# Probability-times-value accumulation for mixers A and B: block order and the PSUM start flags

A Trainium2 kernel in Tile, reviewed for correctness before it was run.

## The reference

~~~python
import jax, jax.numpy as jnp
from jax import lax
import numpy as np
D_MODEL = 1024
BATCH = 1
SEQ = 1024
DEPTH = 2
CTX_LEN = 256
GRID_W = 64
HEAD_DIM = 64
A_HEADS = 4
A_KV_HEADS = 2
A_WINDOW = 128
A_BLOCK = 128
B_HEADS = 4
B_WIN_H = 8
B_WIN_W = 16
C_HEADS = 4
C_Q_RANK = 256
C_KV_RANK = 128
C_NOPE = 64
C_ROPE = 32
C_V = 64
C_BLOCK = 128
D_GROUPS = 4
D_CHUNK = 128
A_W = A_HEADS * HEAD_DIM
A_KV_W = A_KV_HEADS * HEAD_DIM
B_W = B_HEADS * HEAD_DIM
C_W = C_HEADS * C_V
D_WIDTH = D_GROUPS * HEAD_DIM
MIX_W = A_W + B_W + C_W + D_WIDTH
IN_SIZES = (A_KV_W, A_KV_W, B_W, B_W, C_KV_RANK, C_ROPE, A_W, B_W, C_Q_RANK, D_WIDTH, D_WIDTH)
KV_COLS = 2 * A_KV_W + 2 * B_W + C_KV_RANK + C_ROPE
IN_W = KV_COLS + A_W + B_W + C_Q_RANK + 2 * D_WIDTH
FF_HIDDEN = -(-8 * D_MODEL // (3 * 256)) * 256
ROPE_BASE = 10000.0
LN_EPS = 1e-6
NEG_INF = -1e30
DN_ALPHA = (2 * DEPTH) ** 0.25
DN_BETA = (8 * DEPTH) ** -0.25
kernel_name = "hybrid_parallel_group_diffusion_trunk"
def _layer_norm(x, g, b):
    xf = x.astype(jnp.float32)
    xc = xf - jnp.mean(xf, -1, keepdims=True)
    var = jnp.mean(xc * xc, -1, keepdims=True)
    return (xc * lax.rsqrt(var + LN_EPS) * g.astype(jnp.float32) + b.astype(jnp.float32)).astype(x.dtype)
def _rms_norm(x, g):
    xf = x.astype(jnp.float32)
    return (xf * lax.rsqrt(jnp.mean(xf * xf, -1, keepdims=True) + LN_EPS) * g.astype(jnp.float32)).astype(x.dtype)
def _rope_1d(x, pos):
    d = x.shape[-1]
    inv = ROPE_BASE ** (-jnp.arange(0, d, 2, dtype=jnp.float32) / d)
    ang = pos.astype(jnp.float32)[:, None] * inv[None, :]
    cos = jnp.cos(ang)[None, :, None, :]
    sin = jnp.sin(ang)[None, :, None, :]
    x1, x2 = jnp.split(x.astype(jnp.float32), 2, axis=-1)
    return jnp.concatenate([x1 * cos - x2 * sin, x1 * sin + x2 * cos], -1).astype(x.dtype)
def _axial_rope(x, rows, cols):
    half = x.shape[-1] // 2
    return jnp.concatenate([_rope_1d(x[..., :half], rows), _rope_1d(x[..., half:], cols)], -1)
def _heads(t, n, d=HEAD_DIM):
    return t.reshape(t.shape[:-1] + (n, d))
def _dense_attn(q, k, v, scale):
    s = jnp.einsum('bqhd,bkhd->bhqk', q, k).astype(jnp.float32) * scale
    p = jax.nn.softmax(s, axis=-1).astype(v.dtype)
    return jnp.einsum('bhqk,bkhd->bqhd', p, v)
def _mixer_a(q, k, v, kc, vc, qc, sink, rows, cols):
    bsz, seq = q.shape[:2]
    nctx = kc.shape[1]
    grp = A_HEADS // A_KV_HEADS
    nb = seq // A_BLOCK
    nl = 3 * A_BLOCK
    scale = HEAD_DIM ** -0.5
    q = _axial_rope(q, rows, cols)
    k = _axial_rope(k, rows, cols)
    qb = q.reshape(bsz, nb, A_BLOCK, A_KV_HEADS, grp, HEAD_DIM)
    def band(t):
        tp = jnp.pad(t, ((0, 0), (A_BLOCK, A_BLOCK), (0, 0), (0, 0))).reshape(bsz, nb + 2, A_BLOCK, A_KV_HEADS, HEAD_DIM)
        return jnp.concatenate([tp[:, :-2], tp[:, 1:-1], tp[:, 2:]], axis=2)
    kb, vb = band(k), band(v)
    qpos = jnp.arange(seq).reshape(nb, A_BLOCK)
    kpos = (jnp.arange(nb)[:, None] - 1) * A_BLOCK + jnp.arange(nl)[None, :]
    valid = ((jnp.abs(qpos[:, :, None] - kpos[:, None, :]) <= A_WINDOW)
             & (kpos[:, None, :] >= 0) & (kpos[:, None, :] < seq))
    s_loc = jnp.einsum('bnqhgd,bnkhd->bnhgqk', qb, kb).astype(jnp.float32) * scale
    s_loc = jnp.where(valid[None, :, None, None], s_loc, NEG_INF)
    s_ctx = jnp.einsum('bnqhgd,bkhd->bnhgqk', qb, kc).astype(jnp.float32) * scale
    sink_f = sink.astype(jnp.float32).reshape(A_KV_HEADS, grp, 1, 1)
    s_sink = jnp.broadcast_to(sink_f, s_ctx.shape[:-1] + (1,))
    p = jax.nn.softmax(jnp.concatenate([s_loc, s_ctx, s_sink], -1), axis=-1).astype(v.dtype)
    o = (jnp.einsum('bnhgqk,bnkhd->bnqhgd', p[..., :nl], vb)
         + jnp.einsum('bnhgqk,bkhd->bnqhgd', p[..., nl:nl + nctx], vc))
    y = o.reshape(bsz, seq, A_W)
    if qc is None:
        return y, None
    qcg = qc.reshape(bsz, nctx, A_KV_HEADS, grp, HEAD_DIM)
    sc = jnp.einsum('bqhgd,bkhd->bhgqk', qcg, kc).astype(jnp.float32) * scale
    pc = jax.nn.softmax(jnp.concatenate([sc, jnp.broadcast_to(sink_f, sc.shape[:-1] + (1,))], -1), axis=-1)
    yc = jnp.einsum('bhgqk,bkhd->bqhgd', pc[..., :nctx].astype(v.dtype), vc).reshape(bsz, nctx, A_W)
    return y, yc
def _mixer_b(q, k, v, kc, vc, qc, rpb):
    bsz, seq = q.shape[:2]
    n_rows = seq // GRID_W
    wh = min(B_WIN_H, n_rows)
    scale = HEAD_DIM ** -0.5
    qg = q.reshape(bsz, n_rows, GRID_W, B_HEADS, HEAD_DIM)
    kg = k.reshape(bsz, n_rows, GRID_W, B_HEADS, HEAD_DIM)
    vg = v.reshape(bsz, n_rows, GRID_W, B_HEADS, HEAD_DIM)
    r = jnp.arange(n_rows)
    r_start = jnp.clip(r - wh // 2, 0, n_rows - wh)
    row_idx = r_start[:, None] + jnp.arange(wh)[None, :]
    kn = kg[:, row_idx]
    vn = vg[:, row_idx]
    cidx = jnp.arange(GRID_W)
    c_start = jnp.clip(cidx - B_WIN_W // 2, 0, GRID_W - B_WIN_W)
    col_ok = (cidx[None, :] >= c_start[:, None]) & (cidx[None, :] < c_start[:, None] + B_WIN_W)
    dr_i = row_idx - r[:, None] + (B_WIN_H - 1)
    dc_i = jnp.clip(cidx[None, :] - cidx[:, None] + (B_WIN_W - 1), 0, 2 * B_WIN_W - 2)
    bias = rpb.astype(jnp.float32)[:, dr_i[:, None, :, None], dc_i[None, :, None, :]]
    bias = jnp.transpose(bias, (1, 0, 2, 3, 4))
    s = jnp.einsum('brqhd,brjkhd->brhqjk', qg, kn).astype(jnp.float32) * scale + bias[None]
    s = jnp.where(col_ok[:, None, :], s, NEG_INF).reshape(bsz, n_rows, B_HEADS, GRID_W, wh * GRID_W)
    s_ctx = jnp.einsum('brqhd,bkhd->brhqk', qg, kc).astype(jnp.float32) * scale
    p = jax.nn.softmax(jnp.concatenate([s, s_ctx], -1), axis=-1).astype(v.dtype)
    p_loc = p[..., :wh * GRID_W].reshape(bsz, n_rows, B_HEADS, GRID_W, wh, GRID_W)
    o = (jnp.einsum('brhqjk,brjkhd->brqhd', p_loc, vn)
         + jnp.einsum('brhqk,bkhd->brqhd', p[..., wh * GRID_W:], vc))
    y = o.reshape(bsz, seq, B_W)
    if qc is None:
        return y, None
    yc = _dense_attn(qc, kc, vc, scale).reshape(bsz, kc.shape[1], B_W)
    return y, yc
def _mixer_c(cq, ckv, kr, ckv_c, kr_c, cq_c, q_norm, kv_norm, w_uq, w_ukv, rows, cols):
    bsz, seq = cq.shape[:2]
    nctx = ckv_c.shape[1]
    scale = (C_NOPE + C_ROPE) ** -0.5
    def queries(t):
        qh = (_rms_norm(t, q_norm) @ w_uq).reshape(t.shape[:2] + (C_HEADS, C_NOPE + C_ROPE))
        return qh[..., :C_NOPE], qh[..., C_NOPE:]
    def keys_values(t, rk):
        kv = (_rms_norm(t, kv_norm) @ w_ukv).reshape(t.shape[:2] + (C_HEADS, C_NOPE + C_V))
        rk_h = jnp.broadcast_to(rk[:, :, None, :], rk.shape[:2] + (C_HEADS, C_ROPE))
        return jnp.concatenate([kv[..., :C_NOPE], rk_h], -1), kv[..., C_NOPE:]
    k_lat, v_lat = keys_values(ckv, _axial_rope(kr[:, :, None, :], rows, cols)[:, :, 0])
    k_ctx, v_ctx = keys_values(ckv_c, kr_c)
    k_all = jnp.concatenate([k_ctx, k_lat], axis=1)
    v_all = jnp.concatenate([v_ctx, v_lat], axis=1)
    qn, qr = queries(cq)
    q = jnp.concatenate([qn, _axial_rope(qr, rows, cols)], -1)
    nb = seq // C_BLOCK
    qb = jnp.moveaxis(q.reshape(bsz, nb, C_BLOCK, C_HEADS, C_NOPE + C_ROPE), 1, 0)
    o = lax.map(lambda qblk: _dense_attn(qblk, k_all, v_all, scale), qb)
    y = jnp.moveaxis(o, 0, 1).reshape(bsz, seq, C_W)
    if cq_c is None:
        return y, None
    qnc, qrc = queries(cq_c)
    yc = _dense_attn(jnp.concatenate([qnc, qrc], -1), k_ctx, v_ctx, scale).reshape(bsz, nctx, C_W)
    return y, yc
def _mixer_d(du, dv, ln_g, ln_b, ws, bs):
    bsz, length = du.shape[:2]
    nc = length // D_CHUNK
    u = jax.nn.gelu(du)
    v = _layer_norm(jax.nn.gelu(dv), ln_g, ln_b)
    vc = v.reshape(bsz, nc, D_CHUNK, D_GROUPS, HEAD_DIM)
    mixed = jnp.einsum('gts,bcsgd->bctgd', ws, vc) + bs.T[:, :, None]
    return u * mixed.reshape(bsz, length, D_WIDTH)
def _swiglu(h, w_gu, w_down):
    g, u = jnp.split(h @ w_gu, 2, axis=-1)
    return (jax.nn.silu(g) * u) @ w_down
def setup_inputs(seed: int = 0) -> dict:
    key = jax.random.key(seed)
    ks = jax.random.split(key, 24)
    def nrm(k, shape, s):
        return jax.random.normal(k, shape, jnp.float32) * s
    L = DEPTH
    return {
        "x": nrm(ks[0], (BATCH, SEQ, D_MODEL), 1.0),
        "c": nrm(ks[1], (BATCH, D_MODEL), 1.0),
        "ctx": nrm(ks[2], (BATCH, CTX_LEN, D_MODEL), 1.0),
        "c_ctx": nrm(ks[3], (D_MODEL,), 1.0),
        "w_mod": nrm(ks[4], (L, D_MODEL, 6 * D_MODEL), 0.5 * D_MODEL ** -0.5),
        "b_mod": nrm(ks[5], (L, 6 * D_MODEL), 0.02),
        "w_in": nrm(ks[6], (L, D_MODEL, IN_W), D_MODEL ** -0.5),
        "a_sink": nrm(ks[7], (L, A_HEADS), 0.5),
        "b_rpb": nrm(ks[8], (L, B_HEADS, 2 * B_WIN_H - 1, 2 * B_WIN_W - 1), 0.2),
        "c_q_norm": 1.0 + nrm(ks[9], (L, C_Q_RANK), 0.02),
        "c_kv_norm": 1.0 + nrm(ks[10], (L, C_KV_RANK), 0.02),
        "c_w_uq": nrm(ks[11], (L, C_Q_RANK, C_HEADS * (C_NOPE + C_ROPE)), C_Q_RANK ** -0.5),
        "c_w_ukv": nrm(ks[12], (L, C_KV_RANK, C_HEADS * (C_NOPE + C_V)), C_KV_RANK ** -0.5),
        "d_ln_g": 1.0 + nrm(ks[13], (L, D_WIDTH), 0.02),
        "d_ln_b": nrm(ks[14], (L, D_WIDTH), 0.02),
        "d_ws": nrm(ks[15], (L, D_GROUPS, D_CHUNK, D_CHUNK), D_CHUNK ** -0.5),
        "d_bs": 1.0 + nrm(ks[16], (L, D_GROUPS, D_CHUNK), 0.02),
        "w_out": nrm(ks[17], (L, MIX_W, D_MODEL), DN_BETA * MIX_W ** -0.5),
        "ln1_g": 1.0 + nrm(ks[18], (L, D_MODEL), 0.02),
        "ln1_b": nrm(ks[19], (L, D_MODEL), 0.02),
        "w_gu": nrm(ks[20], (L, D_MODEL, 2 * FF_HIDDEN), D_MODEL ** -0.5),
        "w_down": nrm(ks[21], (L, FF_HIDDEN, D_MODEL), DN_BETA * FF_HIDDEN ** -0.5),
        "ln2_g": 1.0 + nrm(ks[22], (L, D_MODEL), 0.02),
        "ln2_b": nrm(ks[23], (L, D_MODEL), 0.02),
    }
def reference(x, c, ctx, c_ctx, w_mod, b_mod, w_in, a_sink, b_rpb, c_q_norm, c_kv_norm, c_w_uq, c_w_ukv,
              d_ln_g, d_ln_b, d_ws, d_bs, w_out, ln1_g, ln1_b, w_gu, w_down, ln2_g, ln2_b):
    seq = x.shape[1]
    t = jnp.arange(seq)
    rows, cols = t // GRID_W, t % GRID_W
    split_at = np.cumsum(IN_SIZES)[:-1].tolist()
    s_c = jax.nn.silu(c)
    s_cc = jax.nn.silu(c_ctx)
    for l in range(DEPTH):
        last = l == DEPTH - 1
        m = jnp.split((s_c @ w_mod[l] + b_mod[l])[:, None, :], 6, axis=-1)
        mc = jnp.split(s_cc @ w_mod[l] + b_mod[l], 6, axis=-1)
        h = x * (1 + m[1]) + m[0]
        hc = ctx * (1 + mc[1]) + mc[0]
        ak, av, bk, bv, cckv, ckr, aq, bq, ccq, du, dv = jnp.split(h @ w_in[l], split_at, axis=-1)
        if last:
            akc, avc, bkc, bvc, cckvc, ckrc = jnp.split(hc @ w_in[l][:, :KV_COLS], split_at[:5], axis=-1)
            aqc = bqc = ccqc = None
        else:
            akc, avc, bkc, bvc, cckvc, ckrc, aqc, bqc, ccqc, duc, dvc = jnp.split(hc @ w_in[l], split_at, axis=-1)
            aqc, bqc = _heads(aqc, A_HEADS), _heads(bqc, B_HEADS)
        ya, yac = _mixer_a(_heads(aq, A_HEADS), _heads(ak, A_KV_HEADS), _heads(av, A_KV_HEADS),
                           _heads(akc, A_KV_HEADS), _heads(avc, A_KV_HEADS), aqc, a_sink[l], rows, cols)
        yb, ybc = _mixer_b(_heads(bq, B_HEADS), _heads(bk, B_HEADS), _heads(bv, B_HEADS),
                           _heads(bkc, B_HEADS), _heads(bvc, B_HEADS), bqc, b_rpb[l])
        yc, ycc = _mixer_c(ccq, cckv, ckr, cckvc, ckrc, ccqc, c_q_norm[l], c_kv_norm[l],
                           c_w_uq[l], c_w_ukv[l], rows, cols)
        yd = _mixer_d(du, dv, d_ln_g[l], d_ln_b[l], d_ws[l], d_bs[l])
        y = jnp.concatenate([ya, yb, yc, yd], axis=-1) @ w_out[l]
        x = _layer_norm(DN_ALPHA * x + m[2] * y, ln1_g[l], ln1_b[l])
        x = _layer_norm(DN_ALPHA * x + m[5] * _swiglu(x * (1 + m[4]) + m[3], w_gu[l], w_down[l]),
                        ln2_g[l], ln2_b[l])
        if not last:
            ydc = _mixer_d(duc, dvc, d_ln_g[l], d_ln_b[l], d_ws[l], d_bs[l])
            y_ctx = jnp.concatenate([yac, ybc, ycc, ydc], axis=-1) @ w_out[l]
            ctx = _layer_norm(DN_ALPHA * ctx + mc[2] * y_ctx, ln1_g[l], ln1_b[l])
            ctx = _layer_norm(DN_ALPHA * ctx + mc[5] * _swiglu(ctx * (1 + mc[4]) + mc[3], w_gu[l], w_down[l]),
                              ln2_g[l], ln2_b[l])
    return x
_drawn_inputs = setup_inputs
def setup_inputs(seed=0):
    import zlib
    import numpy as np
    out = dict(_drawn_inputs(seed))
    spreads = {}
    factors = {'ctx': 6.819,
     'c_ctx': 2.953,
     'b_mod': 5.426,
     'a_sink': 200.0,
     'b_rpb': 64.0,
     'c_q_norm': 8.0,
     'c_kv_norm': 8.0,
     'c_w_uq': 8.0,
     'c_w_ukv': 2.855,
     'd_ln_g': 8.0,
     'd_ln_b': 8.0,
     'd_bs': 8.0}
    for name, (base, spread) in spreads.items():
        noise = np.random.default_rng([zlib.crc32(name.encode()), seed]).standard_normal(out[name].shape)
        drawn = base * np.exp(spread * noise) if base else spread * noise
        out[name] = __import__('jax').numpy.asarray(drawn.astype(out[name].dtype))
    for name, factor in factors.items():
        out[name] = (out[name] * factor).astype(out[name].dtype)
    return out
~~~

## The kernel before

This version passed the check below.

Parts that the change does not touch are left out, as marked.

~~~python
from contextlib import ExitStack, nullcontext
import numpy as np
import concourse.bass as bass
import concourse.tile as tile
from concourse import mybir
from concourse._compat import with_exitstack
from concourse.masks import make_identity
F32 = mybir.dt.float32
R = mybir.dt.float32r
BF = mybir.dt.bfloat16
AF = mybir.ActivationFunctionType
ALU = mybir.AluOpType
AX = mybir.AxisListType
S, CTX, D, DEPTH = 1024, 256, 1024, 2
T = S + CTX
FF = 2816
NHID = FF // 128
ALPHA = (2 * DEPTH) ** 0.25
EPS = 1e-6
NEG = -1e30
C_SCALE = 96 ** -0.5
NSLOT, NTMP = 47, 7
SMALL = {1: 12, 2: 12, 4: 12, 6: 4, 8: 8, 12: 4}
POSTS = {0: (0, 1), 1: (2, 3), 2: (4, 5), 3: (6, 7)}
OUT_LAG, SKEW = (1, 2), (1, 1)
PLAIN = 3
PAUSE = 8
IN_AT = (1, 2, 3, 4)
POOL_A, POOL_B = 1, 4
CTX_LAG, CTX_AT, C_EARLY, F_EARLY = 2, 6, 2, 2
D_LAG, LAST_LAG = 2, 3
MIX_LAG, W_AT, W_EARLY = 3, -0.5, 2
OUT_ORDER = (6, 7, 0, 1, 2, 3, 4, 5)
LEAD_HEAD, PIECE = 1.5, 512
PACK = (((0,), (1,), (2,), (3, 4)), ((3, 4), (5,), (6,), (7,)))
BG_IN = 1
ON_ACT, ON_DVE = (1, 5), (3, 7)
LEAD_PREP, LEAD_Q, PV_PENDING = 1.5, 1.7, 3
DUR_X, DUR_XC, LAGS, SPAN = 1.0, 1.0, (0.4, 0.3, 0.4), 0.9
MI_BLOCKS = [2] + [3] * 5 + [2, 3]
CTX_BATCH = 4
class Weights:
# ... lines 43 to 47 left out
    def load_to(self, n):
        while self.n_load < min(n, len(self.units)):
            ap = self.units[self.n_load]
            w = ap.shape[1]
# ... lines 52 to 55 left out
    def split_to(self, n):
        n = min(n, len(self.units))
        self.load_to(n)
        while self.n_split < n:
            if self.n_split not in self.held:
                t, w = self.raw.pop(self.n_split)
                self.parts[self.n_split] = self.parts_of(t, w, "pool" if POOL_A <= self.n_split < POOL_B else "dve")
            self.n_split += 1
    def parts_of(self, t, w=1024, lo_eng="dve"):
# ... lines 65 to 70 left out
    def get(self, i):
        self.split_to(i + 1)
        return self.parts.pop(i)
class Kern:
    def __init__(self, ctx, tc, a, out):
        self.tc, self.nc, self.a, self.out = tc, tc.nc, a, out
        self.n = 0
        self.cp = ctx.enter_context(tc.tile_pool(name="cp", bufs=1))
        self.sp = ctx.enter_context(tc.tile_pool(name="sp", bufs=NSLOT))
        self.tp = ctx.enter_context(tc.tile_pool(name="tp", bufs=NTMP))
        self.sm = {w: ctx.enter_context(tc.tile_pool(name=f"sm{w}", bufs=n)) for w, n in SMALL.items()}
        self.pp = ctx.enter_context(tc.tile_pool(name="pp", bufs=4, space=bass.MemoryType.PSUM))
        self.ps2 = ctx.enter_context(tc.tile_pool(name="ps2", bufs=2, space=bass.MemoryType.PSUM))
# ... lines 84 to 88 left out
    def slot(self, dt=F32, name="s"):
        return self.sp.tile([128, 1024], dt, tag="s", name=self.nm(name))
    def tmp(self, dt=F32, name="t"):
        return self.tp.tile([128, 512], dt, tag="t", name=self.nm(name))
    def small(self, w, name="m"):
        return self.sm[w].tile([128, w], F32, tag=f"m{w}", name=self.nm(name))
    def p1(self, name="p"):
        return self.pp.tile([128, 512], F32, tag="p", name=self.nm(name))
    def p2(self, name="q"):
        return self.ps2.tile([128, 1024], F32, tag="q", name=self.nm(name))
    def defer(self, lag, fn):
        self.pending.append([lag, fn])
    def tick(self):
        for p in self.pending:
            p[0] -= 1
        while self.pending and self.pending[0][0] <= 0:
            self.pending.pop(0)[1]()
    def flush_one(self):
# ... lines 107 to 114 left out
    def split(self, src, hi, lo, lo_eng="dve"):
# ... lines 116 to 119 left out
        return a.ins, b.ins
    def mm3(self, ps, lh, ll, rh, rl, first, last, more=False):
        mm = self.nc.tensor.matmul
        mm(ps, lh, rh, start=first, stop=False, skip_group_check=more)
        mm(ps, lh, rl, start=False, stop=False, skip_group_check=more)
        mm(ps, ll, rh, start=False, stop=last, skip_group_check=more)
    def rstd(self, var, w=1):
        v = self.small(w, "v")
# ... lines 128 to 145 left out
    def constants(self):
        nc, a, cp = self.nc, self.a, self.cp
        self.idn = cp.tile([128, 128], F32, name="idn")
        make_identity(nc, self.idn)
        self.idr = cp.tile([128, 128], R, name="idr")
        nc.vector.tensor_copy(self.idr, self.idn)
        self.mhalf = cp.tile([128, 2], F32, name="mhalf")
        nc.vector.memset(self.mhalf, -0.5)
        self.nscale = cp.tile([128, 2], F32, name="nscale")
        nc.vector.memset(self.nscale[:, 0:1], 1.0 / 128)
        nc.vector.memset(self.nscale[:, 1:2], 1.0 / 256)
        self.bmod = cp.tile([128, DEPTH, 48], F32, name="bmod_sb")
        nc.scalar.dma_start(out=self.bmod, in_=a["bmod"])
        self.mod = [[cp.tile([128, 48], F32, name=f"mod{l}{c}") for c in range(2)] for l in range(DEPTH)]
        self.sb_in = [[cp.tile([128, 2, 8], F32, name=f"sbi{l}{c}") for c in range(2)] for l in range(DEPTH)]
        self.sb_ff = [[cp.tile([128, 2, 8], F32, name=f"sbf{l}{c}") for c in range(2)] for l in range(DEPTH)]
    def late_constants(self):
        nc, a, cp = self.nc, self.a, self.cp
        self.cols = cp.tile([128, DEPTH, 40], F32, name="cols_sb")
# ... lines 165 to 167 left out
        self.maskA = cp.tile([128, 256], R, name="maskA_sb")
        nc.vector.tensor_copy(self.maskA, m[:, :256])
        self.sink = cp.tile([128, DEPTH * 4], F32, name="sink_sb")
        nc.sync.dma_start(out=self.sink, in_=a["sink"].rearrange("l h -> (l h)").partition_broadcast(128))
        self.nsink = cp.tile([128, DEPTH * 4], F32, name="nsink_sb")
        nc.vector.tensor_scalar(out=self.nsink, in0=self.sink, scalar1=-1.0, scalar2=None, op0=ALU.mult)
    def col(self, l, what, i):
        at = {"ln1g": 0, "ln1b": 8, "ln2g": 16, "ln2b": 24, "qn": 32, "kvn": 34, "bs": 35}[what]
        return self.cols[:, l, at + i:at + i + 1]
    def silu_rows(self, names):
        nc, a = self.nc, self.a
# ... lines 179 to 188 left out
    def mod_tile(self, l, nt, w, cs, keep=False):
        nc = self.nc
        for n, c in enumerate(cs):
            if keep or n + 1 < len(cs):
                j = self.tp.tile([128, 1024], BF, tag="t", name=self.nm("junk"))
# ... lines 194 to 204 left out
    def queue_mod(self, l, vs, cs, pause=0):
# ... lines 206 to 208 left out
        def step(i):
            for n in (i, i + 1):
                if n < len(nts) and n not in held:
                    held[n] = self.mod_load(l, nts[n])
            self.mod_tile(l, nts[i], held[i], cs)
            if i % 8 == 7:
                for c in cs:
                    self.mod_finish(l, c, vs[i // 8])
        self.bg += [lambda i=i: step(i) for i in range(len(nts))]
    def affine_cols(self, dst, l, c, shift, scale, g, b):
        nc, m = self.nc, self.mod[l][c]
# ... lines 220 to 223 left out
        else:
            nc.vector.tensor_tensor(out=dst[:, 0], in0=g, in1=sc, op=ALU.mult)
            nc.vector.tensor_tensor(out=dst[:, 1], in0=b, in1=sc, op=ALU.mult)
            nc.vector.tensor_tensor(out=dst[:, 1], in0=dst[:, 1], in1=sh, op=ALU.add)
    def gate_row(self, l, c, v, pair=False):
        nc = self.nc
        row = self.slot(F32, "row")
        n = 8 if pair else 4
        for part in range(8 // n):
            ps = self.p2("row") if pair else self.p1("row")
            for j in range(n):
                i = 8 * v + n * part + j
                nc.tensor.matmul(
                    ps[:, 128 * j:128 * j + 128], self.mod[l][c][:, i:i + 1].to_broadcast([128, 128]), self.idn,
                    start=True, stop=True,
                )
            nc.scalar.copy(row[:, 128 * n * part:128 * n * part + 128 * n], ps)
# ... lines 241 to 245 left out
    def tok(self, t):
        return (0, 128 * t) if t < 8 else (1, 128 * (t - 8))
    def hT(self, part, kt, c0, n):
        if c0 < S:
            return self.h[part][kt][:, c0:c0 + n]
        return self.hx[part][kt // 4][:, (kt % 4) * 256 + c0 - S:(kt % 4) * 256 + c0 - S + n]
    def alloc_h(self):
        self.h = [[self.slot(R, "h") for _ in range(8)] for _ in range(2)]
    def alloc_hx(self):
        self.hx = [[self.slot(R, "hx") for _ in range(2)] for _ in range(2)]
    def first_stream(self):
# ... lines 257 to 280 left out
        for kt in range(8):
# ... lines 282 to 284 left out
            with after(prev_v):
                self.mod_tile(0, 8 + kt, w1, (0,), True)
                self.mod_tile(0, kt, w0, (0,), True)
            m, sb = self.mod[0][0], self.sb_in[0][0]
            nc.vector.tensor_scalar(
# ... lines 290 to 311 left out
            o = 512 * (kt % 2)
            mm = nc.tensor.matmul
            for x, w, first, end in ((hi, wh, True, False), (hi, wl, False, False), (lo, wh, False, True)):
                for t in range(8):
                    mm(
                        ps[t], x[:, 128 * t:128 * t + 128], w[:, o:o + 512],
                        start=first and kt == 0, stop=end and kt == 7,
                    )
        return ps, [lambda kt=kt: ctx_dots(kt) for kt in sorted(late)]
# ... lines 321 to 337 left out
    def post_c(self, l, t, ps, n):
# ... lines 339 to 361 left out
        def rest():
            tp = self.p1("tc")
            for i in range(0 if q else 2, 3):
                nc.tensor.transpose(tp[:, 128 * i:128 * i + 128], xn[:, 128 * i:128 * i + 128], self.idn)
            nc.tensor.transpose(tp[0:32, 384:512], xn[:, 384:416], self.idn)
            li, c0 = self.tok(t)
            def dst(i):
                return self.cT[i][:, c0:c0 + 128] if li == 0 else self.cTx[:, 256 * i + c0:256 * i + c0 + 128]
            if q:
                for i in range(2):
# ... lines 372 to 404 left out
    def mix_d(self, l, g, u, vh, vl):
# ... lines 406 to 411 left out
        for j in range(4):
            o = ps[:, 256 * j:256 * j + 64 * nt].rearrange("p (t f) -> p t f", f=64)
            wh, wl = self.dws[0][:, 128 * j:128 * j + 128], self.dws[1][:, 128 * j:128 * j + 128]
            self.mm3(o, wh, wl, grp(vh, j), grp(vl, j), True, True)
        for j in range(4):
            o = ps[:, 256 * j:256 * j + 64 * nt].rearrange("p (t f) -> p t f", f=64)
# ... lines 418 to 420 left out
        def rest():
            for k in range(2):
                tp = self.p1("td")
                for t in range(nt):
                    nc.tensor.transpose(
                        tp[:, 128 * t:128 * t + 128], y[:, 256 * t + 128 * k:256 * t + 128 * k + 128], self.idn
                    )
# ... lines 428 to 433 left out
    def chunk(self, l, units, n, tiles, post):
        for t in tiles:
            ps = self.p1("ch")
            w = n(t)
            c0 = 128 * t
            for kt in range(8):
                wh, wl = units[kt // 2]
                o = self.cw * (kt % 2) + self.cw - w if self.cw == 416 else self.cw * (kt % 2)
                self.mm3(
                    ps[:, :w], self.hT(0, kt, c0, 128), self.hT(1, kt, c0, 128), wh[:, o:o + w], wl[:, o:o + w],
                    kt == 0, kt == 7,
                )
# ... lines 446 to 448 left out
    def inproj(self, l):
# ... lines 450 to 454 left out
        def n1(t):
            return 160 if last and t >= 8 else 416
        rows = self.slot(F32, "drow")
        self.drow = rows
# ... lines 459 to 524 left out
        for f in range(10):
# ... lines 526 to 529 left out
            isq = f in (0, 1, 4, 5)
            for g in range(2 if last and isq else 3):
                n = 512 if g < 2 else 256
                ps = self.p1("f")
# ... lines 534 to 572 left out
    def values(self, src, srcx, nf):
        nc = self.nc
        per, nh = 4 // nf, 2 * nf
        at, steps = {}, []
        for t0 in range(0, 10, per):
            n = min(per, 10 - t0)
            def step(t0=t0, n=n):
                s = self.slot(R, "V")
                for j in range(n):
                    for h in range(nh):
                        o = (j * nh + h) * 128
                        at[t0 + j, h] = s[:, o:o + 128]
                tp = self.p1("tv")
                for j in range(n):
                    t = t0 + j
                    for f in range(nf):
                        x = src[f][:, 128 * t:128 * t + 128] if t < 8 else srcx[f][:, 128 * t - S:128 * t - S + 128]
                        o = (j * nf + f) * 128
                        nc.tensor.transpose(tp[:, o:o + 128], x, self.idn)
                self.split_values(tp, s, n * nh)
            steps.append(step)
        return at, steps
    def split_values(self, ps, s, n):
        nc = self.nc
# ... lines 597 to 610 left out
        def go(c):
            x, d, low = src[b:b + 64, c], dst()[:, c], lo()[:, c]
            nc.scalar.activation(out=d[b:b + 64], in_=x, func=AF.Copy, scale=0.125)
            nc.scalar.activation(out=d[64 - b:128 - b], in_=x, func=AF.Copy, scale=0.125)
            nc.vector.scalar_tensor_tensor(
                out=low[b:b + 64], in0=x, scalar=0.125, in1=d[b:b + 64].bitcast(F32), op0=ALU.mult, op1=ALU.subtract
            )
            nc.gpsimd.tensor_copy(low[64 - b:128 - b], low[b:b + 64].bitcast(F32))
        return [lambda c=c: go(c) for c in self.pieces(w)]
    def neg_max(self, out, src, nm, init=None):
        self.nc.vector.tensor_scalar(
            out=out, in0=src, scalar1=-1.0, scalar2=init, op0=ALU.mult, op1=ALU.min, accum_out=nm
        )
    def softmax_tail(self, P, sums, extra=None):
        nc = self.nc
        r = self.small(1, "r")
        if extra is not None:
            nc.vector.tensor_tensor(out=r, in0=sums, in1=extra, op=ALU.add)
            sums = r
        nc.vector.reciprocal(out=r, in_=sums)
        for p in P:
            nc.gpsimd.tensor_scalar(out=p, in0=p, scalar1=r, scalar2=1.0, op0=ALU.mult, op1=ALU.mult)
    def pv_steps(self, u, blocks, width, vals, combine):
        nc = self.nc
        st = {}
        def transpose(k):
            def go():
                tp = self.p1("pt")
                n, parts = 0, []
                for t, c0, get in blocks[k]:
                    ps = get()
                    parts.append((t, c0, n, 128 * len(ps)))
                    for p in ps:
                        nc.tensor.transpose(tp[:, n:n + 128], p, self.idn)
                        n += 128
                s = self.slot(R, "PT")
                nc.scalar.copy(s[:, :n], tp[:, :n])
                nc.vector.tensor_tensor(out=s[:, 512:512 + n], in0=tp[:, :n], in1=s[:, :n].bitcast(F32), op=ALU.subtract)
                st[k] = (parts, s)
                self.pv_pending.append(lambda: multiply(k))
            return go
        def multiply(k):
            parts, s = st.pop(k)
            if k == 0:
                st["y"] = self.p1("y")
            for t, c0, at, n in parts:
                v = vals(t)
                o = st["y"][:, c0:c0 + n]
                nc.tensor.matmul(o, v, s[:, at:at + n], start=k == 0, stop=False)
                nc.tensor.matmul(o, v, s[:, 512 + at:512 + at + n], start=False, stop=k == len(blocks) - 1)
            if k == len(blocks) - 1:
                combine(st["y"])
        def with_lag(k):
            go = transpose(k)
            def step():
                go()
                while len(self.pv_pending) > PV_PENDING:
                    self.pv_pending.pop(0)()
            return step
        return [with_lag(k) for k in range(len(blocks))]
    def combine(self, y, w, outs):
        nc = self.nc
        low = self.tmp()
        nc.scalar.copy(low[0:64, :w], y[64:128, :w])
        for f, o in outs:
            nc.vector.tensor_tensor(out=o, in0=f(y[0:64, :w]), in1=f(low[0:64, :w]), op=ALU.add)
    def unit_ab(self, l, m, h, g):
        nc = self.nc
        H = self.hd[m]
        kv = h // 2 if m == 0 else h
        b = 64 * (kv % 2)
        ctxq = g == 2
        nq = 2 if ctxq else 4
        info = []
        for j in range(nq):
            t = 4 * g + j
            lo_t, hi_t = (0, -1) if ctxq else (max(0, t - 1), min(7, t + 1))
            info.append((t, lo_t, hi_t - lo_t + 1))
        st = {"P": [None] * nq}
        nmx, sums = self.small(4, "nm"), self.small(4, "sums")
        nsink = self.nsink[:, 4 * l + h:4 * l + h + 1]
        def scores(j):
            def go():
                t, lo_t, nb = info[j]
                ps = self.p2("s")
                if ctxq:
                    qs, ql = H["qx"][h][:, 128 * j:128 * j + 128], H["qlx"][h][:, 128 * j:128 * j + 128]
                else:
                    qs, ql = H["q"][h][:, 128 * t:128 * t + 128], H["ql"][h][:, 128 * t:128 * t + 128]
                x, kx = ps[:, 512:768], H["kx"][kv]
                if nb:
                    ks = H["k"][kv][:, 128 * lo_t:128 * (lo_t + nb)]
                    L = ps[:, 512 - 128 * nb:512]
                    nc.tensor.matmul(L, qs, ks, start=True, stop=False)
                    if m == 0:
                        if t > 0:
                            nc.tensor.matmul(ps[:, 128 * (4 - nb):128 * (5 - nb)], self.idr, self.maskA[:, 0:128], start=False, stop=False)
                        if t < 7:
                            nc.tensor.matmul(ps[:, 384:512], self.idr, self.maskA[:, 128:256], start=False, stop=False)
                    else:
                        o = {0: 384, 7: 640}.get(t, 0)
                        for part in H["bias"][h]:
                            nc.tensor.matmul(L, self.idr, part[:, o:o + 128 * nb], start=False, stop=False)
                    nc.tensor.matmul(L, ql, ks, start=False, stop=True)
                nc.tensor.matmul(x, qs, kx, start=True, stop=False)
                nc.tensor.matmul(x, ql, kx, start=False, stop=True)
                w = 128 * nb + 256
                if ctxq:
                    if j == 0:
                        st["slot"] = self.slot(F32, "P")
                    p = st["slot"][:, 512 * j:512 * j + w + 1]
                else:
                    p = self.slot(F32, "P")[:, :w + 1]
                st["P"][j] = p
                if m == 0:
                    nc.gpsimd.tensor_copy(p[:, w:w + 1], nsink)
                self.neg_max(p[:, :w], ps[:, 512 - 128 * nb:768], nmx[:, j:j + 1], nsink if m == 0 else None)
            return go
        def exps(j):
            def go():
                w = 128 * info[j][2] + 256
                p = st["P"][j][:, :w + 1 if m == 0 else w]
                nc.scalar.activation(
                    out=p, in_=p, func=AF.Exp, bias=nmx[:, j:j + 1], scale=-1.0, accum_out=sums[:, j:j + 1]
                )
                self.softmax_tail([p[:, :w]], sums[:, j:j + 1])
            return go
        s1 = []
        for j in range(nq):
            s1.append(scores(j))
            if j:
                s1.append(exps(j - 1))
        s1.append(exps(nq - 1))
        def lat_block(t, js):
            return lambda: [st["P"][j][:, 128 * (t - info[j][1]):128 * (t - info[j][1]) + 128] for j in js]
        def ctx_block(i):
            return lambda: [st["P"][j][:, 128 * (info[j][2] + i):128 * (info[j][2] + i) + 128] for j in range(nq)]
        blocks = [[(8, 0, ctx_block(0))]]
        if not ctxq:
            near = {t: [j for j in range(4) if abs(info[j][0] - t) <= 1] for t in range(8)}
            for ts in PACK[g]:
                blocks.append([(t, 128 * near[t][0], lat_block(t, near[t])) for t in ts])
        blocks.append([(9, 0, ctx_block(1))])
        def fin(y):
            rows = slice(64 * (h % 2), 64 * (h % 2) + 64)
            if m == 0 or ctxq:
                self.combine(y, 128 * nq, [(lambda v: v, self.y_rows(m, g, h // 2)[rows])])
            else:
                outs = []
                for half in range(2):
                    f = lambda v, half=half: v.rearrange("p (c r) -> p c r", r=16)[:, :, 8 * half:8 * half + 8]
                    o = self.y_rows(m, half, h // 2)[rows].rearrange("p (r c) -> p c r", c=64)[:, 32 * g:32 * g + 32, :]
                    outs.append((f, o))
                self.combine(y, 512, outs)
        s2 = self.pv_steps(None, blocks, 128 * nq, lambda t: H["v"][t, kv], fin)
        return s1, s2
    def prep_a(self, l):
        last = l == DEPTH - 1
        q, k, v, x = self.fA[0:2], self.fA[2], self.fA[3], self.fAx
        H = self.hd[0] = {"q": {}, "ql": {}, "k": {}, "qx": {}, "qlx": {}, "kx": {}}
        H["v"], vsteps = self.values([v], [x[:, 768:1024]], 1)
        def start():
            sx = self.slot(R, "kx")
            for i in range(2):
                H["k"][i], H["kx"][i] = self.slot(R, "k"), sx[:, 256 * i:256 * i + 256]
            if not last:
                H["sqx"] = self.slot(R, "qx")
                H["sqlx"] = self.slot(R, "qlx")
        def keys(i):
            return self.stack_k(k, 64 * i, lambda: H["k"][i], 1024) + self.stack_k(
                x[:, 512:768], 64 * i, lambda: H["kx"][i], 256
            )
        def queries(h):
            def go():
                H["q"][h], H["ql"][h] = self.slot(R, "q"), self.slot(R, "ql")
                if not last:
                    H["qx"][h] = H["sqx"][:, 256 * h:256 * h + 256]
                    H["qlx"][h] = H["sqlx"][:, 256 * h:256 * h + 256]
            steps = [go] + self.stack_q(q[h // 2], 64 * (h % 2), lambda: H["q"][h], lambda: H["ql"][h], 1024)
            if not last:
                xq = x[:, 256 * (h // 2):256 * (h // 2) + 256]
                steps += self.stack_q(xq, 64 * (h % 2), lambda: H["qx"][h], lambda: H["qlx"][h], 256)
            return steps
        rest = [queries(h) for h in range(4)]
        return [start] + keys(0) + rest[0] + vsteps + keys(1), rest
    def prep_b(self, l):
        last = l == DEPTH - 1
        q, k, v = self.fB[0:2], self.fB[2:4], self.fB[4:6]
        x = [s[:, 256 * i:256 * i + 256] for s in self.fBx for i in range(4)]
        H = self.hd[1] = {"q": {}, "ql": {}, "k": {}, "qx": {}, "qlx": {}, "kx": {}, "bias": {}}
# ... lines 801 to 806 left out
        def head(h):
            i, b = h // 2, 64 * (h % 2)
            B = {}
# ... lines 810 to 828 left out
    def prep_c(self, l):
        nc, a = self.nc, self.a
        last = l == DEPTH - 1
        H = self.hd[2] = {"k": {}, "kx": {}}
        at = {}
        H["v"] = at
        B = {}
        def alloc():
# ... lines 837 to 845 left out
        def alloc_q():
# ... lines 847 to 852 left out
            nc.sync.dma_start(out=H["rope"], in_=a["ropeC"])
        def parts(src, dst, w):
            return [lambda c=c: self.split(src()[:, c], *(d[:, c] for d in dst())) for c in self.pieces(w)]
        splits = [alloc] + parts(lambda: B["ukv"], lambda: H["wkv"], 512) + parts(lambda: self.cT[2], lambda: H["ckv"], 1024)
        splits += parts(lambda: self.cTx[:, 512:768], lambda: H["ckvx"], 256)
        cq = [alloc_q] + parts(lambda: B["uq"], lambda: H["wq"], 1024)
        for i in range(2):
            cq += parts(lambda i=i: self.cT[i], lambda i=i: H["cq"][i], 1024)
        if not last:
            cq += parts(lambda: self.cTx[:, 0:512], lambda: H["cqx"], 512)
        def keys(hp):
            pair = (2 * hp, 2 * hp + 1)
# ... lines 865 to 869 left out
            def product(g):
# ... lines 871 to 873 left out
                ps = self.p1("kc")
                self.mm3(ps[:, :n], wh, wl, xh, xl, True, True)
                for i in range(2):
                    k = H["k"][2 * hp + i] if g < 2 else H["kx"][2 * hp + i]
# ... lines 878 to 887 left out
        def vals(t0):
            def go():
                s = self.slot(R, "V")
                ps = self.p1("vc")
                for j in range(2):
                    t = t0 + j
                    for hd in range(4):
                        o = (j * 4 + hd) * 128
                        at[t, hd] = s[:, o:o + 128]
                    if t < 8:
                        xh, xl = (x[:, 128 * t:128 * t + 128] for x in H["ckv"])
                    else:
                        xh, xl = (x[:, 128 * t - S:128 * t - S + 128] for x in H["ckvx"])
                    wh, wl = (w[:, 256:512] for w in H["wkv"])
                    self.mm3(ps[:, 256 * j:256 * j + 256], xh, xl, wh, wl, True, True)
                self.split_values(ps, s, 8)
            return go
        return splits + keys(0) + [vals(t) for t in range(0, 10, 2)] + cq, keys(1)
    def queries_c(self, l, h, g):
        nc = self.nc
        H = self.hd[2]
# ... lines 909 to 933 left out
    def unit_c(self, l, h, g, held):
        nc = self.nc
        H = self.hd[2]
# ... lines 937 to 940 left out
        def scores(j):
            def go():
# ... lines 943 to 947 left out
                if not ctxq:
                    ps = self.p2("s")
                    Kh, Kl = H["k"][h]
                    for i in range(2):
                        c = slice(512 * i, 512 * i + 512)
                        self.mm3(ps[:, c], qh, ql, Kh[:, c], Kl[:, c], True, True)
                self.mm3(px[:, :256], qh, ql, kh, kl, True, True)
                if j == 0:
                    st["px"] = self.slot(F32, "Px")
# ... lines 957 to 984 left out
        def lat_block(t):
            return lambda: [st["p", j][:, 128 * t:128 * t + 128] for j in range(4)]
        def ctx_block(i):
            return lambda: [st["px"][:, 256 * j + 128 * i:256 * j + 128 * i + 128] for j in range(nq)]
        blocks = [[(8, 0, ctx_block(0))]]
        if not ctxq:
            blocks += [[(t, 0, lat_block(t))] for t in range(8)]
        blocks.append([(9, 0, ctx_block(1))])
        def fin(y):
            rows = slice(64 * (h % 2), 64 * (h % 2) + 64)
            self.combine(y, 128 * nq, [(lambda v: v, self.y_rows(2, g, h // 2)[rows])])
        return s1, self.pv_steps(None, blocks, 128 * nq, lambda t: H["v"][t, h], fin)
    def attention(self, l):
        last = l == DEPTH - 1
# ... lines 999 to 1013 left out
        for h in range(4):
            for g in groups:
                prep = []
                if h == 0 and g == 0:
                    prep = [lambda: self.alloc_y(2, last)] + first
                if h == 1 and g == 1:
                    prep = k1
                go, held = self.queries_c(l, h, g)
                units.append((prep, go, lambda h=h, g=g, held=held: self.unit_c(l, h, g, held)))
        steps = []
        def place(at, fns, span=1.0):
            for i, f in enumerate(fns):
                steps.append((at + span * (i + 0.5) / len(fns), len(steps), f))
        first_c = 8 * len(groups)
        dur = [(DUR_X if n < first_c else DUR_XC) if n % len(groups) == 2 else 1.0 for n in range(len(units))]
        at = [sum(dur[:n]) for n in range(len(units) + 1)]
        for n, (prep, go, make) in enumerate(units):
            s1, s2 = make()
            lead = LEAD_PREP if len(prep) > 12 else LEAD_HEAD
            place(at[n] - lead, prep, lead - 0.1)
            if go:
                place(max(at[n] - LEAD_Q, at[first_c] - 0.1), [go], 0.05)
            place(at[n], s1, dur[n])
            place(at[n + 1] + LAGS[0 if n < first_c // 2 else 1 if n < first_c else 2], s2, dur[n] * SPAN)
        place(at[-1] + W_AT, [lambda i=i: self.ws.split_to(self.w_out[l] + i + 1) for i in range(W_EARLY)], 0.5)
        for _, _, f in sorted(steps, key=lambda x: x[:2]):
            f()
        while self.pv_pending:
            self.pv_pending.pop(0)()
    def alloc_y(self, m, last):
        self.y[m] = [self.slot(F32, "y") for _ in range(2)]
        if m == 0 and not last:
            self.yx[0] = self.slot(F32, "yx")
    def to_stream(self, l, dst, tiles, zs, sb, kts=range(8)):
        nc = self.nc
        n = len(tiles)
        for kt in kts:
            tp = self.p1("th")
            for i, z in enumerate(zs):
                nc.tensor.transpose(tp[:, 128 * i:128 * i + 128], z[:, 128 * kt:128 * kt + 128], self.idn)
            hi, lo = dst(0, kt, 128 * tiles[0], 128 * n), dst(1, kt, 128 * tiles[0], 128 * n)
            x = self.tmp()[:, :128 * n]
# ... lines 1056 to 1064 left out
            else:
                nc.gpsimd.tensor_scalar(out=lo, in0=x, scalar1=bi, scalar2=1.0, op0=ALU.add, op1=ALU.mult)
    def h2(self, part, kt, c0, n):
        g = c0 // 512
        c = c0 - 512 * g
        if g < 2:
            return self.g[part][g][kt // 2][:, 512 * (kt % 2) + c:512 * (kt % 2) + c + n]
# ... lines 1072 to 1079 left out
    def outproj(self, l):
# ... lines 1081 to 1087 left out
        W = {}
# ... lines 1089 to 1091 left out
        def prepare(t):
# ... lines 1093 to 1096 left out
            if t < 8:
                parts = [(256 * q, 256, self.y[q][t // 4], 512, 128 * (t % 4)) for q in (3, 0, 1, 2)]
            else:
                parts = [(512 * q, 512, self.yx[q], 256, 128 * (t - 8)) for q in (0, 1)]
            for o, n, y, w, c in parts:
                v = lambda s: s[:, o:o + n].rearrange("p (k c) -> p k c", c=128)
                self.split(y.rearrange("p (k c) -> p k c", c=w)[:, :, c:c + 128], v(yh), v(yl))
        def product(t, i):
# ... lines 1105 to 1110 left out
            (yh, yl), (wh, wl) = ys[t], W[i]
            for n, (x, w) in enumerate(((yh, wh), (yh, wl), (yl, wh))):
                for half in range(2):
                    o = slice(512 * half, 512 * half + 512)
                    nc.tensor.matmul(ps[t][:, o], x[:, c], w[:, o], start=i == 0 and n == 0, stop=i == 7 and n == 2)
        def finish(t):
            nonlocal row, zs
# ... lines 1118 to 1139 left out
        for g in groups:
# ... lines 1141 to 1144 left out
            skew = SKEW[1 if g[-1] == nt - 1 else 0]
            for i in range(8 + skew * (len(g) - 1)):
                for k, t in enumerate(g):
                    if 0 <= i - skew * k < 8:
                        product(t, i - skew * k)
# ... lines 1150 to 1154 left out
    def ffn(self, l):
        self.ffn_up(l)
        self.ffn_down(l)
    def store_hid(self, j, c0, x):
        self.nc.sync.dma_start(out=self.hidden[128 * j:128 * j + 128, c0:c0 + x.shape[1]], in_=x)
    def up_plain(self, l, j, order):
        nc, ws = self.nc, self.ws
# ... lines 1162 to 1186 left out
    def sums_of_h(self, last):
# ... lines 1188 to 1210 left out
        def third(i):
            x = st["T3"] = self.slot(F32, "T")
            tt(out=x, in0=st["T2"], in1=f(q["11", 0, i]), op=ALU.subtract)
            tt(out=x, in0=x, in1=f(q["11", 1, i]), op=ALU.subtract)
        def parts(n, i):
            hi, lo = self.slot(R, n), self.slot(R, n)
            self.split(st[n], hi, lo)
            self.hs[n][0][i], self.hs[n][1][i] = hi, lo
        steps = []
        for i in range(2):
            steps += [
                lambda i=i: first(i), lambda i=i: parts("T1", i),
                lambda i=i: from_quarter("T2", i, "22", "T1"), lambda i=i: parts("T2", i),
                lambda i=i: third(i), lambda i=i: parts("T3", i),
                lambda i=i: from_quarter("T4", i, "21", "T2"), lambda i=i: parts("T4", i),
            ]
        if not last:
# ... lines 1228 to 1270 left out
    def mm12(self, ps, w, h, first, n=512):
        wh, wl = w
        for k in range(4):
# ... lines 1274 to 1276 left out
            else:
                hh, hl = (x[0][:, 256 * k:256 * k + 256] for x in h)
            self.mm3(ps, wh[:, c], wl[:, c], hh, hl, first and k == 0, k == 3, not first)
    def ffn_up(self, l):
        nc, ws = self.nc, self.ws
# ... lines 1282 to 1301 left out
        else:
# ... lines 1303 to 1306 left out
            ]
        for j, order in enumerate(orders):
            self.up_plain(l, j, order)
        self.bg = self.up_background(l)
# ... lines 1311 to 1313 left out
        for j in range(PLAIN, NHID):
            nW, prep = self.sums_of_w(l, j + 1) if j + 1 < NHID else ({}, [lambda: None] * 6)
            if j + 1 == NHID:
                prep = self.down_first(l)
            if last and j == NHID - 2:
                self.rows = [self.gate_row(l, 0, 5, True)]
            X = self.p1("X")
            self.mm12(X, W["g1"], hs["11"], True)
            prep[0]()
            self.background()
            Y = self.p1("Y")
            self.mm12(Y, W["S2"], hs["T2"], True)
            e = self.tmp()
            nc.scalar.copy(e, X)
# ... lines 1328 to 1331 left out
            A = self.p1("A")
            self.mm12(A, W["S1"], hs["T1"], True)
            nc.vector.tensor_tensor(out=e, in0=Y, in1=e, op=ALU.add)
            prep[2]()
            B = self.p1("B")
            self.mm12(B, W["S3"], hs["T3"], True)
            h1 = self.tmp()
            nc.vector.tensor_tensor(out=h1, in0=A, in1=e, op=ALU.add)
            self.background()
            self.mm12(X, W["g2"], hs["21"], False)
            nc.vector.tensor_tensor(out=h1, in0=B, in1=h1, op=ALU.add)
            if not last:
                cx = self.p2("cx")
                pg, pu = cx[:, 0:256], cx[:, 512:768]
                self.mm12(pg, W["g1"], hs["x1"], True, 256)
                self.mm12(pg, W["g2"], hs["x2"], False, 256)
            prep[3]()
            self.background()
            self.mm12(A, W["S4"], hs["22"], False)
            s0 = self.tmp()
            nc.scalar.activation(out=s0, in_=X, func=AF.Silu)
            prep[4]()
            if not last:
                sx = self.tmp()[:, :256]
                nc.scalar.activation(out=sx, in_=pg, func=AF.Silu)
                self.mm12(pu, W["S1"], hs["x1"], True, 256)
                self.mm12(pu, W["u2"], hs["xd"], False, 256)
            self.mm12(B, W["u2"], hs["T4"], False)
            s1 = self.tmp()
            nc.vector.tensor_tensor(out=s1, in0=A, in1=e, op=ALU.add)
# ... lines 1362 to 1374 left out
            W = nW
# ... lines 1376 to 1454 left out
    def ctx_steps(self, js):
        nc = self.nc
        st = {}
        def fetch():
            x = st["x"] = self.slot(F32, "hraw")
            for i, j in enumerate(js):
                nc.sync.dma_start(out=x[:, CTX * i:CTX * i + CTX], in_=self.hidden[128 * j:128 * j + 128, S:T])
        def parts():
            n = CTX * len(js)
            h = self.slot(R, "hidx"), self.slot(R, "hidx")
# ... lines 1465 to 1524 left out
    def ffn_down(self, l):
# ... lines 1526 to 1529 left out
        acc = {}
        def down_tile(t, js, halves=False):
            ps = self.p2("d")
            todo = []
# ... lines 1534 to 1675 left out
def kernel(**inputs):
# ... lines 1677 to 1680 left out
    L = DEPTH
# ... lines 1682 to 1733 left out
    a = {
        k[3:]: nc.dram_tensor(k, x.shape, mybir.dt.from_np(x.dtype), kind="ExternalInput").ap()
        for k, x in arrays.items()
    }
    out = nc.dram_tensor("out", (S, D), F32, kind="ExternalOutput").ap()
# ... lines 1739 to 1743 left out
~~~

## The change

The latent units of mixers A and B now multiply their local key tiles first and both context tiles last, so the first transposes no longer wait for all four probability rows of a unit. The first local tile does not span the whole output, so only the very first matmul of the unit carries the start flag. That flag clears the written bits of the whole bank, and each later matmul adds where a column has been written and overwrites where it has not. The group check is skipped for these matmuls, because one group now opens columns step by step.

~~~diff
--- before.py
+++ after.py
@@ -652,13 +652,15 @@
         def multiply(k):
             parts, s = st.pop(k)
             if k == 0:
                 st["y"] = self.p1("y")
-            for t, c0, at, n in parts:
+            for i, (t, c0, at, n) in enumerate(parts):
                 v = vals(t)
                 o = st["y"][:, c0:c0 + n]
-                nc.tensor.matmul(o, v, s[:, at:at + n], start=k == 0, stop=False)
-                nc.tensor.matmul(o, v, s[:, 512 + at:512 + at + n], start=False, stop=k == len(blocks) - 1)
+                nc.tensor.matmul(o, v, s[:, at:at + n], start=k == 0 and i == 0, stop=False, skip_group_check=True)
+                nc.tensor.matmul(
+                    o, v, s[:, 512 + at:512 + at + n], start=False, stop=k == len(blocks) - 1, skip_group_check=True
+                )
             if k == len(blocks) - 1:
                 combine(st["y"])
         def with_lag(k):
             go = transpose(k)
@@ -744,14 +746,14 @@
         def lat_block(t, js):
             return lambda: [st["P"][j][:, 128 * (t - info[j][1]):128 * (t - info[j][1]) + 128] for j in js]
         def ctx_block(i):
             return lambda: [st["P"][j][:, 128 * (info[j][2] + i):128 * (info[j][2] + i) + 128] for j in range(nq)]
-        blocks = [[(8, 0, ctx_block(0))]]
+        blocks = []
         if not ctxq:
             near = {t: [j for j in range(4) if abs(info[j][0] - t) <= 1] for t in range(8)}
             for ts in PACK[g]:
                 blocks.append([(t, 128 * near[t][0], lat_block(t, near[t])) for t in ts])
-        blocks.append([(9, 0, ctx_block(1))])
+        blocks += [[(8 + i, 0, ctx_block(i))] for i in range(2)]
         def fin(y):
             rows = slice(64 * (h % 2), 64 * (h % 2) + 64)
             if m == 0 or ctxq:
                 self.combine(y, 128 * nq, [(lambda v: v, self.y_rows(m, g, h // 2)[rows])])
~~~

## The check

The check is the build for the chip, then a run in the instruction-level simulator with its race detector on. The run must end, and the outputs must be finite and agree with the reference within bounds. The ways it can end:

A. it passes
B. a data race: two accesses to the same memory (SBUF, PSUM or DRAM) that nothing orders, a PSUM bank conflict among them
C. a semaphore race: a wait that different increments can meet, or an increment or clear that is not ordered with a wait and can change what the wait sees
D. deadlock or hang: instructions wait on each other for ever, whether the build finds the cycle, the simulator stops, or the run times out
E. NaN or inf turns up in an output or on the way
F. wrong values: finite, but they differ from the reference by more than the check allows
G. a read of memory that was never written or still holds another tile's data, or an access out of bounds
H. the build refuses the kernel: no space, an operand or instruction that the hardware rules do not allow, or a check of the builder such as low-precision accumulation
I. the chip stops the program with an error

## The review, before the run

**PSUM written bits of `y` (main risk).** `st["y"] = self.p1("y")` is `[128, 512]` F32, which is exactly one 2 KiB bank, so no other tile shares it. `start=k == 0 and i == 0` leaves one start per unit. The Trainium skill's PSUM page says a start clears the bits of the whole bank in every quadrant it writes. It also says a later matmul without start decides between add and overwrite element by element. The value tile is `s[:, o:o + 128]`, so the output has 128 partitions and all four quadrants are cleared.

Columns for g = 0, where `info[j][0]` is 0..3:
- t=0 writes 0:256 with start.
- t=1 writes 0:384, so 0:256 adds and 256:384 overwrites.
- t=2 writes 128:512, so 384:512 overwrites.
- t=3 writes 256:512 and t=4 writes 384:512; both add.
- Tiles 8 and 9 write 0:512 and add.

Columns for g = 1, where tokens are 4..7:
- `PACK[1][0]` is `(3, 4)`. t=3 writes 0:128 with start. t=4 has i=1, so no start, and writes 0:256.
- t=5 writes 0:384, t=6 writes 128:512, t=7 writes 256:512, then the two context tiles write 0:512.

Every column is overwritten once and added to afterwards. Without `i == 0`, t=4 would have cleared the bits of t=3 and lost its sum; the condition prevents that. The low-part matmul of each pair has `start=False` and covers the same columns as its high part.

**Order of the matmuls.** In g = 1, t=6 and t=7 do not overlap the start matmul's 0:128. They overlap t=4 or t=5, which overlap it in turn, and all of them write one bank of one tensor on one in-order engine. Same-bank dependency tracking keeps the chain. `combine` reads 0:512 after the last context matmul, which covers every column and carries `stop`.

**Other callers of `pv_steps`.** Mixer C still begins with `[(8, 0, ctx_block(0))]`, which is full width with one entry per block, so its start is unchanged. A context unit (`ctxq`) gets `[8], [9]` as before, each `128 * nq` = 256 wide.

**Slots and deadlock.** A latent unit still has 6 blocks: 4 local and 2 context. The sequence of `p1("pt")`, `slot(R, "PT")` and `p1("y")` allocations is the same, with the same `PV_PENDING` lag. The widest block is still 512 columns, so `s[:, 512:512 + n]` fits. The P slots are still released after tile 9's transpose. The first block now needs fewer P rows than before, so no new wait arises.

**Values.** `vals(t)` looks up `H["v"][t, kv]`. `values` builds tiles in ascending t, and the old first block already needed tile 8. Tiles 0 to 7 therefore exist when they are now used first.

**Closures and arguments.** `ctx_block(i)` is called inside the comprehension and binds its own i. `skip_group_check` is already passed to matmul in `mm3`.

**Numerics.** The same products are summed in fp32 in another order, so only rounding changes.

**Races.** No new engine touches `y`. PE writes it, then ScalarE and VectorE read it in `combine` under generated semaphores.

**Least trust.** The t=1 matmul of g = 0 and the t=4 matmul of g = 1 mix added and never-written columns in one instruction. If the simulator cleared bits only under the start's own columns, or counted such an accumulate as a read, stale data or a refusal would follow. A simulator that follows the written bits treats the clear columns as plain overwrites, and `skip_group_check=True` skips the group check.

Chances: A 0.87, B 0.01, C 0.005, D 0.015, E 0.01, F 0.04, G 0.03, H 0.015, I 0.005.

Forecast: A

## The result

The version passed the check. It also gave the right result on a Trainium2 chip.

## Which parts matter

Each of these was run through the same check:

- the change without its part at lines 748 to 748 (from `blocks = [[(8, 0, ctx_block(0))]]`) of the kernel before: gave wrong values ("output 0 (1, 1024, 1024): relative error 6.244e-01 (under 2e-2 is asked for); farthest at (0, 804, 275): 6.058901786804199 for -2.2732958793640137")
- the change without its part at lines 753 to 753 (from `blocks.append([(9, 0, ctx_block(1))])`) of the kernel before: gave wrong values ("output 0 (1, 1024, 1024): relative error 6.579e-01 (under 2e-2 is asked for); farthest at (0, 883, 184): 2.946624517440796 for -6.467418670654297")

## Why

The riskiest place is the one bank behind `st["y"]`. It comes from `self.p1("y")`, `[128, 512]` F32, which fills exactly one 2 KiB bank. Before the change the first block was the context tile `(8, 0, ctx_block(0))`, which spans all `128 * nq` columns, so its start matmul opened every column at once. Now a latent unit begins with a narrower local tile, and no single matmul opens the whole width.

What keeps the sums right is `start=k == 0 and i == 0`: one start per unit. By the Trainium skill's PSUM page, a start clears the written bits of the whole bank in the quadrants it writes. A later matmul without start adds where the bit is set and overwrites where it is clear.

The counts for g = 0:
- The start tile t=0 writes 0:256.
- t=1 adds on 0:256 and overwrites 256:384.
- t=2 writes 128:512 and so overwrites 384:512.
- Everything after that adds.

For g = 1 the first block is `(3, 4)`:
- t=3 starts on 0:128.
- t=4 (i=1) adds on 0:128 and overwrites 128:256.
- t=5 opens 256:384, and t=6 opens 384:512.

The second matmul of each pair covers the same columns with `start=False`, so it always adds.

The small slip here would be to leave `start=k == 0`. In g = 1, t=4 would then start as well and overwrite 0:128, and the product of t=3 would be lost. In g = 0 the first block has one entry, so nothing would show there. That slip was not run.

The start must also run first. All of these matmuls are on TensorE and write one bank of one tile, and Tile orders accesses to the same bank of a tensor. Their columns also form an overlapping chain back to the start. `combine(st["y"])` is called only after the last block, so it reads a finished sum.

The second risky place is the block list, and here the runs decide. The edit has two halves that must agree: `blocks = []` removes context tile 8 from the front, and `blocks += [[(8 + i, 0, ctx_block(i))] for i in range(2)]` puts tiles 8 and 9 at the end.

- With the first half left out, tile 8 stands at the front and again at the end, so its product is added twice. That run gave a relative error of 6.244e-01.
- With the second half left out, only tile 9 follows the local tiles and the product of tile 8 is missing. That run gave 6.579e-01.

In both cases `sums` still covers every key once, so the numerator no longer matches the normalisation. Context units are hit as well: they would have blocks 8, 8, 9 or only 9.

Mixer C shares `pv_steps`. Its first block is still full width with a single entry, so the new condition gives the same flags as the old one.

Neither partial run touches the flags. The evidence therefore does not show by experiment that `i == 0` is needed, nor that `skip_group_check=True` is. It also gives no timing, so whether the new order starts transposes sooner is open.

## On a chip

A simulator pass alone would leave open whether silicon clears and sets the written bits as the simulator does; here the version also gave the right result on a Trainium2 chip. The Trainium skill's PSUM page says that on trn2 the bits act per 32-partition quadrant and column, and the 128 columns of each value tile give every output 128 partitions, which makes that no different from a bit per element here. Nothing shown gives the speed on the chip.

## The review in hindsight

The forecast was right. The deciding step was to write out the columns of each local tile for both latent groups and conclude "Every column is overwritten once and added to afterwards", together with the remark that without `i == 0` t=4 would have cleared the bits of t=3.

One thin spot: the review checked block counts ("6 blocks: 4 local and 2 context") but did not say in so many words that each key tile appears exactly once. That is the property both partial runs break. The count alone does not give it, but the column lists of the review do for the latent units, since they name each key tile once.

Its doubt about a simulator that clears bits "only under the start's own columns" was answered by the pass, which agrees with the rule that a start clears the whole bank; the chip run agrees with it too.

## What to carry to other kernels

When an accumulation is reordered so that a narrow piece comes first, write out the columns of every matmul. Check that the accumulation issues exactly one start in the bank, that it is its first matmul there, that it writes every 32-partition quadrant the later matmuls write, and that each column is overwritten once before anything adds to it. When an item moves from the front of a list to its end, count each item in the new list: the runs show that a list with an item left in twice or dropped can build, run and give finite wrong numbers.
